# A change to a kernel

A Trainium2 kernel in Tile. Each change is traced through the code before it is run; then its result is given, and at the end why.

## The inputs

From the reference program:

~~~python
D_MODEL = 1024
BATCH = 1
SEQ = 2048
DEPTH = 1
N_MIXERS = 3
HEAD_DIM = 64
N_HEADS = D_MODEL // HEAD_DIM
REL_BUCKETS = 32
REL_MAX_DIST = 2048
Q_BLOCK = 128
LN_EPS = 1e-5
GLA_HEADS = 4
GLA_DK = D_MODEL // 2 // GLA_HEADS
GLA_DV = D_MODEL // GLA_HEADS
GLA_GATE_RANK = 16
GLA_TAU = 16.0
GLA_CHUNK = 64
GLA_IN = 2 * GLA_HEADS * GLA_DK + 2 * GLA_HEADS * GLA_DV + GLA_GATE_RANK
NSA_KV_GROUPS = 4
NSA_Q_PER_KV = N_HEADS // NSA_KV_GROUPS
CMP_LEN = 32
CMP_STRIDE = 16
CMP_HIDDEN = 256
SEL_LEN = 64
SEL_TOP = 16
WIN_LEN = 512
NSA_IN = N_HEADS * HEAD_DIM + 6 * NSA_KV_GROUPS * HEAD_DIM + 3 * N_HEADS
DIL_GROUPS = ((128, 1), (512, 4), (2048, 16))
DIL_IN = len(DIL_GROUPS) * 3 * N_HEADS * HEAD_DIM
D_FF = 2816
CONV_W = 3
DN_ALPHA = (2 * DEPTH) ** 0.25
DN_BETA = (8 * DEPTH) ** -0.25
kernel_name = "hybrid_gla_nsa_dilated_deepnorm"
_drawn_inputs = setup_inputs
def setup_inputs(seed: int = 0) -> dict:
    key = jax.random.key(seed)
    keys = iter(jax.random.split(key, 32))
    def nrm(shape, std):
        return std * jax.random.normal(next(keys), shape, jnp.float32)
    n_a, n_b, n_c = (len(range(m, DEPTH, N_MIXERS)) for m in range(N_MIXERS))
    D = D_MODEL
    hd = N_HEADS * HEAD_DIM
    return {
        'x': nrm((BATCH, SEQ, D), 1.0),
        'c': nrm((BATCH, D), 1.0),
        'rel_table': nrm((REL_BUCKETS, N_HEADS), 0.5),
        'mod_w': nrm((DEPTH, 2, D, 3 * D), 0.5 * D ** -0.5),
        'mod_b': nrm((DEPTH, 2, 3 * D), 0.02),
        'ln_g': 1.0 + nrm((DEPTH, 2, D), 0.02),
        'ln_b': nrm((DEPTH, 2, D), 0.02),
        'gla_w_in': nrm((n_a, D, GLA_IN), D ** -0.5),
        'gla_w_a2': nrm((n_a, GLA_GATE_RANK, GLA_HEADS * GLA_DK), GLA_GATE_RANK ** -0.5),
        'gla_b_a': nrm((n_a, GLA_HEADS * GLA_DK), 0.1),
        'gla_norm_g': 1.0 + nrm((n_a, GLA_DV), 0.02),
        'gla_w_o': nrm((n_a, GLA_HEADS * GLA_DV, D), DN_BETA * (GLA_HEADS * GLA_DV) ** -0.5),
        'nsa_w_in': nrm((n_b, D, NSA_IN), D ** -0.5),
        'nsa_cmp_pe': nrm((n_b, 2, CMP_LEN, HEAD_DIM), 0.1),
        'nsa_cmp_w1': nrm((n_b, 2, CMP_LEN * HEAD_DIM, CMP_HIDDEN), (CMP_LEN * HEAD_DIM) ** -0.5),
        'nsa_cmp_b1': nrm((n_b, 2, CMP_HIDDEN), 0.02),
        'nsa_cmp_w2': nrm((n_b, 2, CMP_HIDDEN, HEAD_DIM), CMP_HIDDEN ** -0.5),
        'nsa_w_o': nrm((n_b, hd, D), DN_BETA * hd ** -0.5),
        'dil_w_in': nrm((n_c, D, DIL_IN), D ** -0.5),
        'dil_w_o': nrm((n_c, hd, D), DN_BETA * hd ** -0.5),
        'ffn_w_up': nrm((DEPTH, D, 2 * D_FF), D ** -0.5),
        'ffn_conv_w': nrm((DEPTH, CONV_W, D_FF), CONV_W ** -0.5),
        'ffn_conv_b': nrm((DEPTH, D_FF), 0.02),
        'ffn_w_down': nrm((DEPTH, D_FF, D), DN_BETA * D_FF ** -0.5),
    }
def setup_inputs(seed=0):
    import zlib
    import numpy as np
    out = dict(_drawn_inputs(seed))
    spreads = {}
    factors = {'gla_b_a': 3.161, 'gla_norm_g': 21.464, 'ffn_conv_b': 8.0}
    for name, (base, spread) in spreads.items():
        noise = np.random.default_rng([zlib.crc32(name.encode()), seed]).standard_normal(out[name].shape)
        drawn = base * np.exp(spread * noise) if base else spread * noise
        out[name] = __import__('jax').numpy.asarray(drawn.astype(out[name].dtype))
    for name, factor in factors.items():
        out[name] = (out[name] * factor).astype(out[name].dtype)
    return out
~~~

## The kernel

This version passes the check below. Parts that the changes do not touch are left out, as marked.

~~~python
from contextlib import ExitStack
import concourse.bass as bass
import concourse.tile as tile
from concourse import mybir
from concourse.masks import make_identity
from concourse._compat import with_exitstack
F32 = mybir.dt.float32
F32R = mybir.dt.float32r
U32 = mybir.dt.uint32
AF = mybir.ActivationFunctionType
ALU = mybir.AluOpType
PSUM = bass.MemoryType.PSUM
DRAM = bass.MemoryType.DRAM
P = 128
D = 1024
S = 2048
KT = D // P
NH = 4
DV = 256
TB = 512
NTB = S // TB
CH = 64
DFF = 2816
NJ = DFF // P
# ... lines 25 to 56 left out
):
    nc = tc.nc
    load = nc.sync.dma_start
    store = nc.sync.dma_start
    const = ctx.enter_context(tc.tile_pool(name="const", bufs=1))
    smp = ctx.enter_context(tc.tile_pool(name="smp", bufs=6))
    rawp = ctx.enter_context(tc.tile_pool(name="rawp", bufs=4))
    hlp = ctx.enter_context(tc.tile_pool(name="hlp", bufs=4))
    t2p = ctx.enter_context(tc.tile_pool(name="t2p", bufs=5))
    zp = ctx.enter_context(tc.tile_pool(name="zp", bufs=4))
    ps = ctx.enter_context(tc.tile_pool(name="ps", bufs=1, space=PSUM))
    dram = ctx.enter_context(tc.tile_pool(name="dram", bufs=1, space=DRAM))
    def order(later, earlier):
        tc.add_manual_dep(later.ins, earlier.ins.name,
                          mybir.DependencyInfo(mybir.DependencyClass.NoSync, mybir.DependencyReason.DATA),
                          reason="issue order")
    def load_later(dst, src):
        order(load(dst, src), stream_loads[-1])
    def psum(tag, bufs=1):
        return ps.tile([P, 512], F32, tag=tag, name="ps_" + tag, bufs=bufs)
    def raw_tile(name="raw"):
        return rawp.tile([P, 1024], F32, tag="raw", name=name)
    def z_tile(name="z"):
        return zp.tile([P, 1024], F32, tag="z", name=name)
# ... lines 81 to 89 left out
    def split(h, l, src, lsrc=None):
        accs["copy"] = nc.scalar.copy(h, src)
        if "last" in accs:
            order(accs["copy"], accs["last"])
        return nc.vector.tensor_tensor(l, src if lsrc is None else lsrc, h.bitcast(F32), op=ALU.subtract)
# ... lines 95 to 98 left out
    stream = []
# ... lines 100 to 105 left out
    accs = {}
    def load_unit():
        src = stream[len(stream_loads)][0]
        raw = src() if callable(src) else raw_tile()
        stream_loads.append(None if callable(src) else load(raw, src))
        loaded.append(raw)
    def issue(n):
        while len(issued) < min(n, len(stream), stop[0]):
# ... lines 114 to 121 left out
            raw = loaded.pop(0)
# ... lines 123 to 163 left out
    cw_sb = const.tile([P, NJ, 3], F32, name="cw_sb")
    cb_sb = const.tile([P, NJ], F32, name="cb_sb")
# ... lines 166 to 174 left out
    wq_d = [dram.tile([P, 2, 1024], F32, name=f"wq_d{n}") for n in range(16)]
# ... lines 176 to 178 left out
    xm1_d = [[dram.tile([P, 1024], F32, name=f"xm1_d{t}_{r}") for r in range(4)] for t in range(NTB)]
# ... lines 180 to 183 left out
    e_d = [[dram.tile([P, 1024], F32, name=f"e_d{t}_{h}") for h in range(NH)] for t in range(NTB)]
    g_d = [[dram.tile([P, 1024], F32, name=f"g_d{t}_{h}") for h in range(NH)] for t in range(NTB)]
    xm2_d = [[dram.tile([P, 2, TB], F32, name=f"xm2_d{t}_{k}") for k in range(4)] for t in range(NTB)]
    G2_d = dram.tile([P, D], F32, name="G2_d")
    def mod_load(t, s, pr, q):
        src = mws[s, 2 * pr:2 * pr + 2, q // 2, :, q % 2 * 512:q % 2 * 512 + 512]
        load(t.rearrange("p (k c) -> p k c", k=2), src.rearrange("k p c -> p k c"))
    def mod_row(raws, dk):
        return raws[dk // 2].rearrange("p (k d c) -> p k d c", k=2, d=2)[:, :, dk % 2]
    def mod_row1(s, pr, raws, after):
        accs[s, pr] = t2p.tile([P, 2, 256], F32, tag="t2", name="macc")
        order(nc.scalar.activation(accs[s, pr], mod_row(raws, 0), AF.Copy, scale=cs[:, 0:1]), after)
    def mod_acc(s):
        return t2p.tile([P, 2, 256], F32, tag="t2", name="macc")
    def mod_cols(s, pr, qs, raws=None, rows=range(KT), seq=None, after=None):
        if raws is None or s == 1:
            raws = {} if raws is None else raws
            for q in qs:
                raws[q] = raw_tile("mraw")
                mod_load(raws[q], s, pr, q)
        for dk in rows:
            if dk // 2 not in qs:
                continue
            wk = mod_row(raws, dk)
            sc = cs[:, dk:dk + 1]
            if dk == 0:
                accs[s, pr] = mod_acc(s)
                i = nc.vector.tensor_scalar(accs[s, pr], wk, sc, None, op0=ALU.mult)
            else:
                acc = accs[s, pr]
                i = nc.vector.scalar_tensor_tensor(acc, wk, sc, acc, op0=ALU.mult, op1=ALU.add)
            if seq is not None:
                seq(i)
            if after is not None:
                order(i, after)
                after = None
            accs["mod"] = i
    def mod_fin(s, pr, pm=None):
        acc = accs.pop((s, pr))
# ... lines 223 to 225 left out
        for c in range(4):
            mm = nc.tensor.matmul(pm[:, c:c + 1], acc[:, c // 2, c % 2 * P:c % 2 * P + P], one,
                                  start=not resumed, stop=True, skip_group_check=resumed)
        return mm, nc.vector.tensor_tensor(md[:, s, 2 * pr:2 * pr + 2], pm[:, 0:4].rearrange("p (k c) -> p k c", k=2),
# ... lines 230 to 238 stand in the diff
        else:
            nc.vector.scalar_tensor_tensor(acc, raw, cs[:, dk:dk + 1], acc, op0=ALU.mult, op1=ALU.add)
    def gate_end(s, gs):
        mb = raw_tile("graw")
        load(mb, mbg[s:s + 1].partition_broadcast(P))
        for hf in range(2):
            pm = psum("w", 4)
            sl = slice(hf * 512, hf * 512 + 512)
            nc.tensor.matmul(pm, ones, gs["acc"][:, sl], start=True, stop=True)
            nc.vector.scalar_tensor_tensor(gs["acc"][:, sl], pm, 1.0, mb[:, sl], op0=ALU.add, op1=ALU.add)
# ... lines 249 to 252 left out
    def x_pre(hf, pr):
        b11, b21, b22, b12 = [(raw_tile if hf == 0 else z_tile)("xp") for _ in range(4)]
# ... lines 255 to 265 left out
    PROD = (0, 1, 5, 4, 6, 3, 2)
    def u_tile(up, name="U"):
        return up.tile([P, 1032], F32, tag="U", name=name, bufs=2)
    def x_stage(up, hf, i):
        raws = []
        for pr in range(2):
            if hf == 0 and i in PROD[:4]:
                r = u_tile(up, "xs")[:, 0:1024]
            else:
                r = z_tile("xs")
# ... lines 276 to 281 left out
    def x_tile(pool, i):
        tag = "xa" if i in PROD[:4] else "xb"
        return pool.tile([P, 2, 1024], F32R, tag=tag, name="xc", bufs=8 if tag == "xa" else 6)
    def x_fill(pool, X, i, raws, tiles=()):
        X[i] = []
        for pr in range(2):
# ... lines 288 to 294 left out
    lo, hi = slice(0, 512), slice(512, 1024)
# ... lines 296 to 299 left out
        return dict(hf=hf, j=j, wu=wu, wg=wg, d2=wh_d[j], d3=ws_d[j])
# ... lines 301 to 322 left out
    def at_unit(u, fn, *a):
        steps.setdefault(u, []).append((fn, a))
# ... lines 325 to 338 left out
    def w_h1(W):
        W["h1"] = hl_tile("h1")
        split(W["h1"][:, 0], W["h1"][:, 1], W["wg"])
# ... lines 342 to 352 left out
    def keep(po, name):
        t = t2p.tile([P, 512], F32, tag="t2", name=name)
        return t, nc.scalar.copy(t, po)
    pad = ctx.enter_context(tc.tile_pool(name="pad", bufs=1, side="right"))
    eps = pad.tile([P, 56], F32, name="eps")
    gp = ctx.enter_context(tc.tile_pool(name="gp", bufs=1, side="right"))
    if True:
        actx, evx, xbx, abx = ExitStack(), ExitStack(), ExitStack(), ExitStack()
        smx = actx.enter_context(tc.tile_pool(name="smx", bufs=1, side="right"))
        evp = evx.enter_context(tc.tile_pool(name="evp", bufs=1, side="right", reuse_waits="tile"))
        xbp = xbx.enter_context(tc.tile_pool(name="xbp", bufs=1, reuse_waits="tile"))
        h3_pool[0] = evp
        xrow = x.rearrange("(t p) d -> t p d", p=P)
        def ev_tile(name):
            return evp.tile([P, 1024], F32, tag="ev", name=name, bufs=4)
        def modulate(r, pr):
            for k in range(2):
                kt = 2 * pr + k
                rk = r[:, k * 512:k * 512 + 512]
                nc.scalar.activation(rk, rk, AF.Identity, bias=md[:, 0, kt, 0:1], scale=md[:, 0, kt, 1:2])
        for n in range(8):
            stream.append((wab[n], None, None, None))
        RAW = {0: 0, 1: 2, 3: 6}
        vraw = {}
        for hf in range(2):
            for i in PROD:
                for u in range(2):
                    src = wab[8 + RAW[i] + u] if i in RAW else wvc_d[i][u]
                    if hf == 0 and i in (0, 1, 5, 4):
                        src = lambda u=u, k={0: 0, 1: 1, 5: 0, 4: 3}[i]: vraw[u][k]
                    stream.append((src, None, None, None))
        V0, R0, V1, R1, B0 = 0, 14, 34, 48, 68
# ... lines 385 to 394 left out
            xr = z_tile("xraw")
# ... lines 396 to 402 left out
        def spin(n, pm, after=None):
            for _ in range(n):
# ... lines 405 to 407 left out
                after = mm
            return after
        def at_decays(u, tb, heads):
            at_unit(u - 2, a3_load, tb)
            at_unit(u, decays, tb, heads)
# ... lines 413 to 420 left out
        mod_cols(0, 0, range(4), start[0][0], [dk for dk in range(KT) if dk not in dict(PE_ROWS)], seq=seq)
# ... lines 422 to 433 left out
        def waw_tile(pool, tag, bufs):
            return pool.tile([P, KT, 128], F32R, tag=tag, name="waw", bufs=bufs)[:, :, 0:96]
        waw_v = waw_d.rearrange("p (k c) -> p k c", k=KT)[:, :, 0:96]
        waw = waw_tile(evp, "h3", 1)
        def make_waw():
            wv = waw.rearrange("p k (r c) -> p k r c", r=3)
            wb = war[:, :, None, :].to_broadcast([P, KT, 3, 16])
            cast = nc.scalar.copy(wv[:, :, :, 0:16], wb)
            order(cast, dve[-1])
            yield cast
            nc.vector.tensor_tensor(wv[:, :, :, 16:32], wb, wv[:, :, :, 0:16].bitcast(F32), op=ALU.subtract)
            store(waw_v, waw.bitcast(F32))
        w2s = smx.tile([96, 512], F32R, name="w2s")
        def make_w2s():
            w2r = t2p.tile([96, 512], F32, tag="t2", name="w2r")
            load(w2r, wa2)
            order(nc.scalar.copy(w2s, w2r), accs["last"])
            nc.vector.tensor_tensor(w2s[64:96], w2r[64:96], w2s[64:96].bitcast(F32), op=ALU.subtract)
        smask = smx.tile([P, TB], F32, name="smask")
        nc.vector.memset(smask, 1.0)
        nc.vector.memset(smask.rearrange("p (c t) -> p c t", t=CH)[:, :, 0:1], 0.0)
        def mod2():
            nc.vector.tensor_tensor(A2, lnc[:, 0], md[:, 1, :, 1], op=ALU.mult)
# ... lines 457 to 463 stand in the diff
        def decays(tb, heads):
            ld = nc.scalar.preload_act_table_set("natural_log_exp_and_others")
            if last_silu:
                order(ld, last_silu[-1])
            if "u3" in accs:
                order(ld, accs["u3"])
            A3 = a3.pop(tb)
            for h in heads:
# ... lines 472 to 474 left out
                az = t2p.tile([P, TB], F32, tag="t2", name="az")
                mn = t2p.tile([P, TB], F32, tag="t2", name="mn")
                nc.scalar.activation(mn, lg, AF.Identity, bias=bah)
                i0 = nc.scalar.activation(az, mn, AF.Abs)
                if h == heads[0]:
                    order(ld, i0)
                nc.vector.tensor_scalar(mn, mn, 0.0, None, op0=ALU.min)
                order(nc.scalar.activation(az, az, AF.Exp, scale=-1.0), ld)
# ... lines 483 to 492 stand in the diff
                    end = kt == KT - 1 and n == len(xs[kt]) - 1
                    nc.tensor.matmul(pa[0:96], w[:, kt], xm[0], start=kt == 0 and n == 0, stop=False)
                    nc.tensor.matmul(pa[0:96], w[:, kt], xm[1], start=False, stop=end)
        def evac_a(pa, tb):
            A3 = t2p.tile([96, TB], F32R, tag="t2", name="A3")
            nc.scalar.copy(A3, pa[0:96])
# ... lines 499 to 505 stand in the diff
            if tb == 2:
                xs = [[X[0][k]] for k in range(4)] + [[X[1][k]] for k in range(4)]
            else:
                xs = [[X[0][k], X[4][k]] for k in range(4)] + [[X[2][k]] for k in range(4)]
            pa = psum("w", 4)
            mm_a(pa, w, xs, range(KT))
            evac_a(pa, tb)
        def x_put(X, i, pr, raw, t=None):
            if t is None:
                t = x_tile(xbp, i)
            if X[i] is None:
                X[i] = [None] * 4
            split(t[:, 0], t[:, 1], raw)
            for k in range(2):
                X[i][2 * pr + k] = t[:, 0, k * 512:k * 512 + 512], t[:, 1, k * 512:k * 512 + 512]
        def s_part(banks, u, xm, lo_last=False):
# ... lines 522 to 542 left out
        def qk_out(tb, h, pq, pk):
            t = raw_tile("qk")
            nc.scalar.copy(t[:, 0:512], pq)
            nc.scalar.copy(t[:, 512:1024], pk)
            store(qk_d[tb][h], t)
        X = [None] * 7
        x1 = []
        def gemm_start():
            banks = [psum("mm", 4) for _ in range(4)]
            pq, pk, pa = psum("w", 4), psum("w", 4), psum("w", 4)
            fw = []
            xm = []
            xt = {}
            def make(pr):
                mm, i = mod_fin(0, pr, pm0 if pr == 0 else None)
                if pr < 2:
                    seq(i)
                if pr == 0:
                    spin(SPIN[1], ps_spin, mm)
                    seq(accs["hl"])
                t = xt[pr] = x_tile(xbp, pr // 2)
                los = []
                for k in range(2):
                    kt = 2 * pr + k
                    sl = slice(k * 512, k * 512 + 512)
                    r = start[pr][1][:, sl]
                    b, a = md[:, 0, kt, 0:1], md[:, 0, kt, 1:2]
                    hi = nc.scalar.activation(t[:, 0, sl], r, AF.Identity, bias=b, scale=a)
# ... lines 571 to 573 left out
                    else:
                        rr = r
                        hi = nc.scalar.activation(r, r, AF.Identity, bias=b, scale=a)
                    los.append((t[:, 0, sl], t[:, 1, sl], rr))
                    xm.append((t[:, 0, sl], t[:, 1, sl]))
                if pr == 1:
                    mod_cols(0, 2, range(4), start[2][0], range(1, 4), seq)
                for th, tl, rr in los:
                    lo = nc.vector.tensor_tensor(tl, rr, th.bitcast(F32), op=ALU.subtract)
# ... lines 583 to 588 left out
            hi, lo = make(0)
# ... lines 590 to 597 left out
            hi = next(decay_w)
            next(decay_w, None)
            for pr in range(4):
# ... lines 601 to 630 left out
                if pr < 3:
                    hi, lo = make(pr + 1)
# ... lines 633 to 677 left out
        def t_first(pr):
            b11, b21, b12, b22 = tok(pr)
            add(nc.vector, b11, b12, b11, SUB)
            x_put(X, 4, pr, b11)
            add(nc.vector, b11, b22, b11, SUB)
            x_put(X, 5, pr, b11)
        def t_6(pr):
            b11, b21, b12, b22 = tok(pr)
            add(nc.vector, b12, b22, b12, SUB)
            x_put(X, 6, pr, b12)
        def t_3(pr):
            b11, b21, b12, b22 = tok(pr)
            add(nc.vector, b21, b21, b11, SUB)
            x_put(X, 3, pr, b21)
# ... lines 692 to 698 stand in the diff
        def v_group(hf, X):
            A = [psum("mm", 4) for _ in range(4)]
            C = p1 = u2 = u3 = None
            def ev_half(name):
                two = [ev_tile(name) for _ in range(2)]
                return [two[t // 2][:, t % 2 * 512:t % 2 * 512 + 512] for t in range(4)]
            for i in PROD:
                if i in (1, 4):
                    C = [psum("w", 4) for _ in range(4)]
# ... lines 708 to 743 left out
        def r_load(hf, h):
            W = dict(hf=0, half=hf, j=h, d2=None, d3=None, wu=raw_tile("wu"), wg=raw_tile("wg"))
# ... lines 746 to 748 left out
        def r_gate(p):
            mmk(p["pa"], w_parts(p["W"], 3), p["X"][3], False)
            done_x(p, 3)
        def r_up(p, after=None):
# ... lines 753 to 764 stand in the diff
            a = nc.scalar.activation(p["r1"], p["r1"], AF.Silu)
            if after is not None:
                order(a, after)
# ... lines 768 to 771 left out
        def x_stage1(i):
            raws = []
            for pr in range(2):
                r = z_tile("xs")
                half_k, b = X_AT[i] if i < 4 else (0, 0)
                load(r, xm1_d[2 + b][2 * half_k + pr] if i < 3 else xt1_d[i][pr])
# ... lines 778 to 786 left out
        def r_iter(W, Wn, prev, X, refill):
# ... lines 788 to 791 left out
            pa = p["pa"] = psum("mm", 4)
            prod(0, pa, True)
            p1, _ = keep(pa, "p1")
# ... lines 795 to 802 left out
            p["r0"] = ev_tile("r0")
# ... lines 804 to 819 left out
            prod(6, pa, False)
            u3, u3i = keep(pa, "u3")
            accs["u3"] = u3i
# ... lines 823 to 834 left out
            w_sums1(rw["W"])
            w_h0(rw["W"])
        def r_first2():
            w_sums2(rw["W"])
            w_h2(rw["W"])
        def r_group(hf, X, XN):
            W, prev = rw["W"], None
            w_h3(W)
            for h in range(NH):
                Wn = r_load(hf, h + 1) if h + 1 < NH else None
                if h + 1 == NH and XN is not None:
                    nexts.extend(PROD)
                    for _ in range(2):
                        x_stage1(nexts.pop(0))
                prev = r_iter(W, Wn, prev, X, XN if h + 1 == NH else None)
                W = Wn
            r_gate(prev)
            r_up(prev)
            r_end(prev)
        def x_prep(pr):
            b11, b12, b21, b22 = [z_tile("xp") for _ in range(4)]
            for r, tb, p in ((b11, 2, pr), (b12, 3, pr), (b22, 3, pr + 2), (b21, 2, pr + 2)):
                load(r, xT[tb, p])
                modulate(r, p)
                store(xm1_d[tb][p], r)
# ... lines 860 to 863 left out
            store(xt1_d[6][pr], b12)
            sub(b22, b22, b11)
# ... lines 866 to 877 stand in the diff
                         (8, t_2, 0), (9, t_2, 1)):
            at_unit(V0 + k, f, pr)
# ... lines 880 to 912 stand in the diff
        at_unit(R0 + 16, lambda: (stop.__setitem__(0, NS["v1"]), issue(NS["v0"] + 1)))
# ... lines 914 to 927 stand in the diff
        at_unit(R1 + 14, lambda: (load_unit(), load_unit()))
        at_unit(R1 + 16, lambda: (stop.__setitem__(0, 1 << 30), issue(NS["v1"] + 1)))
        at_unit(R1 + 18, lambda: issue(NS["v1"] + 2))
        r_group(1, XN1, None)
        assert pos[0] == B0, pos
        xbx.close()
        evx.close()
        ab = abx.enter_context(tc.tile_pool(name="ab", bufs=1, reuse_waits="tile"))
        actp = actx.enter_context(tc.tile_pool(name="actp", bufs=1, side="right", reuse_waits="tile"))
        attm = [ab.tile([P, 2, P], F32, name=f"attm{i}") for i in range(2)]
        for t in attm:
            nc.vector.memset(t, 0.0)
        S32 = ab.tile([P, NH, DV], F32, name="S32")
# ... lines 941 to 951 stand in the diff
            nc.gpsimd.tensor_copy(el[:, 0], ev[:, :, 0, CH - 1])
            nc.gpsimd.tensor_copy(el[:, 2], ev[:, :, 1, CH - 1])
            nc.gpsimd.tensor_tensor(el[:, 1], el[:, 0], el[:, 2], op=ALU.mult)
            Q32 = ab.tile([P, 4, 192], F32, tag="Q32", name="Q32")
# ... lines 956 to 960 left out
            Q = ab.tile([P, 2, 4, 192], F32R, tag="Q", name="Q", bufs=2)
            split(Q[:, 0], Q[:, 1], Q32)
            H["Q"] = Q
            KI32 = t2p.tile([P, TB], F32, tag="t2", name="KI32")
            nc.vector.tensor_tensor(KI32, qk[:, 1], E[:, 1], op=ALU.mult)
            KI = zp.tile([P, 2, 512], F32R, tag="z", name="KI")
            split(KI[:, 0], KI[:, 1], KI32)
            kk = KI32.rearrange("p (s c t) -> p s c t", s=4, c=2)
            d = el[:, 1:3].rearrange("p c s -> p s c")[:, :, :, None].to_broadcast([P, 4, 2, CH])
            nc.vector.tensor_tensor(kk, kk, d, op=ALU.mult)
            H["KI"], H["KK"] = KI, KI32
        def head_v(H):
            H["v"] = []
            for s in range(4):
                v = ab.tile([P, 2, DV], F32R, tag="v", name="v", bufs=6)
                load(v.bitcast(F32), v_d[H["tb"]][s][H["h"] // 2].rearrange("p (n s c) -> p n s c", n=2, s=2)[:, H["h"] % 2])
                H["v"].append(v)
        def head_r(H):
            H["sr"] = ab.tile([P, 2, 512], F32, tag="sr", name="sr", bufs=2)
            load(H["sr"], r_d[H["tb"]][H["h"]].rearrange("p (s c) -> p s c", s=2))
        def head_a(H):
# ... lines 982 to 984 left out
            KTt = zp.tile([P, 2, 512], F32R, tag="z", name="KTt")
            split(KTt[:, 0], KTt[:, 1], pt)
            H["KT"] = KTt
            KI, Q = H["KI"], H["Q"]
            H["at"] = []
            for g in range(2):
                pa = psum("w", 4)
                pav = pa[:, 0:384].rearrange("p (s c) -> p s c", s=2)
# ... lines 993 to 1003 left out
        def head_b(H):
# ... lines 1005 to 1031 left out
        def head_c(H):
            h, v, Q = H["h"], H["v"], H["Q"]
# ... lines 1034 to 1053 left out
        def head_d(H):
# ... lines 1055 to 1061 left out
        def normalise(z, after=None):
# ... lines 1063 to 1073 left out
        def ln1(tb, t, zs, after=None):
            normalise(zs[t], after)
            store(zn_d[tb * 4 + t], zs[t])
        def ln1_out(tb, zs, prs, by_act=False):
            for pr in prs:
                if zs is None:
                    z = z_tile("zc")
                    for t in range(4):
                        load(z[:, t * 256:t * 256 + 256], zn_d[tb * 4 + t][:, pr * 256:pr * 256 + 256])
                for k in range(2):
# ... lines 1084 to 1088 left out
                    xt = t2p.tile([P, TB], F32, tag="t2", name="xt")
                    if by_act:
                        nc.scalar.activation(xt, pt, AF.Identity, bias=B2[:, kt:kt + 1], scale=A2[:, kt:kt + 1])
                    else:
                        nc.vector.tensor_scalar(xt, pt, A2[:, kt:kt + 1], B2[:, kt:kt + 1], op0=ALU.mult, op1=ALU.add)
                    store(xm2_d[tb][pr][:, k], xt)
        operand = {}
        def xg_tile():
            return actp.tile([P, 2, 1024], F32R, tag="xg", name="xg", bufs=5)
# ... lines 1098 to 1105 stand in the diff
                xs.append((t[:, 0, k * 512:k * 512 + 512], t[:, 1, k * 512:k * 512 + 512]))
        zs_of = {}
        def load_z(tb):
            zs = zs_of[tb] = []
            for t in range(4):
                z = z_tile() if tb == NTB - 1 else actp.tile([P, D], F32, tag="zs", name="zs", bufs=4)
                load(z, xrow[tb * 4 + t])
                zs.append(z)
        def q_segment(tb):
            key = "Q", tb
            for ps_ in range(2):
                banks = [psum("mm", 4) for _ in range(4)]
                for u in range(4):
                    s_part(banks, u, operand[key])
# ... lines 1120 to 1124 left out
        def o_segment(tb):
            gated, zs = operand["O", tb], zs_of[tb]
# ... lines 1127 to 1148 left out
        def first_w():
            first["W"] = w_load(0, 0)
            first["x"] = [raw_tile("xs") for pr in range(2)]
            for pr in range(2):
                load(first["x"][pr], xt_d[0][3][pr])
        late_up = {}
        def part_end():
            abx.close()
            late_up["up"] = ctx.enter_context(tc.tile_pool(name="up", bufs=1, reuse_waits="tile"))
            late_up["X0"] = [None] * 7
            for i in PROD[:4]:
                tiles = [x_tile(late_up["up"], i) for pr in range(2)]
                x_fill(late_up["up"], late_up["X0"], i, x_stage(late_up["up"], 0, i), tiles)
        head = []
        for m in range(16):
# ... lines 1164 to 1170 stand in the diff
            for pr in range(4):
                if n == 0:
                    get(key, pr)
                else:
# ... lines 1175 to 1189 stand in the diff
        at_unit(B0 + 47, x_pre, 0, 1)
        at_unit(B0 + 49, first_w)
        at_unit(B0 + 53, lambda: (w_sums1(first["W"]), w_h0(first["W"])))
        at_unit(B0 + 54, lambda: (w_sums2(first["W"]), w_h2(first["W"])))
        for kind, tb in SEG:
            (q_segment if kind == "Q" else o_segment)(tb)
        assert not steps, steps
        zs_last = zs_of[NTB - 1]
        up, X0, XN = late_up["up"], late_up["X0"], [None] * 7
        actx.close()
    ur = ctx.enter_context(tc.tile_pool(name="ur", bufs=1, side="right", reuse_waits="tile"))
    if True:
        h3_pool[0] = ur
        def prod(st, i, po, first):
            mm = mmk(po, w_parts(st["W"], i), st["X"][i], first)
            if st["refill"] is not None:
                x_fill(up if i in PROD[:4] else ur, st["refill"], i, ahead_x.pop(0))
                if len(nextx) > 0:
                    ahead_x.append(x_stage(up, 1, nextx.pop(0)))
            return mm
        def hid_tile(name):
            return ur.tile([P, 512], F32, tag="hid", name=name, bufs=6)
        def conv_a(U, b, j):
            ct = hid_tile("ct")
            o = 512 * b
            nc.scalar.activation(ct, U[:, o + 2:o + 514], AF.Identity, bias=cb_sb[:, j:j + 1], scale=cw_sb[:, j, 2:3])
# ... lines 1216 to 1225 left out
        held = []
# ... lines 1227 to 1282 left out
        def prev_end(p, after):
            silu(p["h1"], after)
# ... lines 1285 to 1287 left out
        def x_halves(i):
            X0[i] = []
            for pr in range(2):
                t = x_tile(ur, i)
                half, b = X_AT[i] if i < 4 else (0, 0)
                for k in range(2):
                    r = hid_tile("xs")
                    load(r, xm2_d[b][2 * half + pr][:, k] if i < 3 else xt_d[0][i][pr][:, k * 512:k * 512 + 512])
                    h = t[:, :, k * 512:k * 512 + 512]
                    accs["crit"] = split(h[:, 0], h[:, 1], r)
# ... lines 1298 to 1303 stand in the diff
        prev = None
        for n in range(2 * NJ):
            hf, j = divmod(n, NJ)
            Wn = w_load((n + 1) // NJ, (n + 1) % NJ) if n + 1 < 2 * NJ else None
            if n == NJ - 2:
                for _ in range(2):
                    ahead_x.append(x_stage(up, 1, nextx.pop(0)))
            st = dict(j=j, hf=hf, W=W, X=X0 if hf == 0 else XN, refill=XN if n == NJ - 1 else None)
            pa = st["pa"] = psum("mm", 4)
            prod(st, 0, pa, True)
            p1, _ = keep(pa, "p1")
            if hf == 1 and j % 2 == 1:
                down_fold(j // 2, G2)
# ... lines 1317 to 1323 left out
            U = st["U"] = u_tile(up)
# ... lines 1325 to 1350 left out
            prod(st, 6, pa, False)
            u3, u3i = keep(pa, "u3")
# ... lines 1353 to 1358 left out
            if hf == 1 and j % 2 == 1:
                down_sums(j // 2)
# ... lines 1361 to 1369 stand in the diff
            for f, *a in todo.pop(n, ()):
                f(*a)
# ... lines 1372 to 1379 left out
    def row(i):
        if i < 2:
            r = gp.tile([P, D], F32, tag="G", name="row0") if i == 0 else ur.tile([P, D], F32, tag="h3", name="row1")
# ... lines 1383 to 1420 left out
    acc, acct = {}, {}
    def init_acc(p, b, t):
# ... lines 1423 to 1428 left out
        acc[p, b, t] = a, smp.tile([P, 4], F32, tag="lsm", name="lsm", bufs=15)
# ... lines 1430 to 1470 left out
    INTO = {0: ("A", 0, 0, False), 1: ("C", 0, 0, True), 4: ("C", 1, 1, False), 5: ("A", 0, 1, False),
# ... lines 1472 to 1476 left out
    for p in range(2):
        bank = {"A": [None] * 4, "C": [None] * 4}
        for i in ORDER:
            kind, b, half, whole = INTO[i]
# ... lines 1481 to 1529 left out
def _layout(i):
# ... lines 1531 to 1548 left out
    for hf in range(2):
# ... lines 1550 to 1557 left out
    return dict(
# ... lines 1559 to 1563 left out
        wab=np.stack(units), wr=np.stack(rs), wa=win[:, 3072:3088].reshape(KT, P, 16).transpose(1, 0, 2),
        wa2=np.concatenate([f(i["gla_w_a2"])[0]] * 6, axis=0), ba=f(i["gla_b_a"])[0].reshape(NH, P).T,
        ng=f(i["gla_norm_g"])[0].reshape(2, P).T, wup=np.stack(ups),
        cw=f(i["ffn_conv_w"])[0].reshape(3, NJ, P).transpose(2, 1, 0), cb=f(i["ffn_conv_b"])[0].reshape(NJ, P).T,
# ... lines 1568 to 1586 left out
~~~

## The check

Each version is built for the chip and then run in the instruction-level simulator with its race detector on. The run must end, and the outputs must be finite and agree with the reference within bounds. A version can fail by a data race, a semaphore race, a deadlock, NaN or inf, wrong values, a read of memory that it has not written, or a refusal by the build. The simulator fills memory that was never written with NaN and refuses most reads of bytes that still belong to an earlier tile. Tile gives a tile its slot at its first write; tiles of one tag take their slots in the order in which the code first writes them, while other ready work may be reordered; a deadlock over slots is found when the kernel is built. The race detector takes semaphore waits and drains, with what follows from them, as order. Queue order serves between TensorE's matmuls and transposes, except in the row-tile case below; on another engine it does not order a compute instruction's write after an earlier compute instruction's read, whatever the distance. It also counts as data races, when nothing orders them, two engines on one PSUM bank and 32-partition quadrant, reads included; two matmuls from different row tiles of one tiling mode into one bank and quadrant; and two Pool instructions in which different Q7 cores both read or both write the same 16 partitions, the cores being counted from each operand's start partition. A wait on an engine's compute instruction covers its earlier compute instructions. Most reads of SBUF or PSUM bytes last written under another tensor's name are refused, padding included.

## Change 1, to the kernel above

~~~diff
--- before.py
+++ after.py
@@ -230,9 +230,9 @@
                                            mbs_sb[:, s, 2 * pr:2 * pr + 2], op=ALU.add)
     def gate_step(s, dk, gs):
         if dk == 0:
-            gs["acc"] = gp.tile([P, D], F32, tag="G", name="G1") if s == 0 else z_tile("gacc")
+            gs["acc"] = gp.tile([P, D], F32, tag="G", name="G")
         acc = gs["acc"]
-        raw = raw_tile("graw")
+        raw = z_tile("graw") if s == 0 else raw_tile("graw")
         load(raw, mwg[s, dk])
         if dk == 0:
             nc.vector.tensor_scalar(acc, raw, cs[:, 0:1], None, op0=ALU.mult)
@@ -457,7 +457,7 @@
             nc.vector.tensor_tensor(B2, lnc[:, 1], md[:, 1, :, 1], op=ALU.mult)
             nc.vector.tensor_tensor(B2, B2, md[:, 1, :, 0], op=ALU.add)
         last_silu, last_exp = [], []
-        a3 = {}
+        a3, edir = {}, {}
         def a3_load(tb):
             a3[tb] = t2p.tile([P, TB], F32R, tag="t2", name="A3")[0:96]
             load(a3[tb].bitcast(F32), a3_d[tb])
@@ -483,10 +483,15 @@
                 nc.scalar.activation(az, az, AF.Ln, bias=1.0)
                 nc.vector.tensor_tensor(mn, mn, az, op=ALU.subtract)
                 nc.vector.tensor_tensor_scan(az, smask, mn, 0.0, op0=ALU.mult, op1=ALU.add)
-                E = raw_tile("E")
+                if tb < 2:
+                    E = raw_tile("E")
+                else:
+                    edir[tb, h] = ab.tile([P, 2, 512], F32, tag="E", name="E")
+                    E = edir[tb, h].rearrange("p s c -> p (s c)")
                 nc.scalar.activation(E[:, 0:512], az, AF.Exp, scale=1.0 / 16.0)
                 last_exp.append(nc.scalar.activation(E[:, 512:1024], az, AF.Exp, scale=-1.0 / 16.0))
-                store(e_d[tb][h], E)
+                if tb < 2:
+                    store(e_d[tb][h], E)
         def mm_a(pa, w, xs, kts):
             for kt in kts:
                 for n, xm in enumerate(xs[kt]):
@@ -499,7 +504,7 @@
             nc.vector.tensor_tensor(A3[32:64], pa[32:64], A3[32:64].bitcast(F32), op=ALU.subtract)
             store(a3_d[tb], A3.bitcast(F32))
         def waw_load():
-            accs["waw"] = waw_tile(rawp, "raw", 4)
+            accs["waw"] = waw_tile(zp, "z", 4)
             load(accs["waw"].bitcast(F32), waw_v)
         def gate_rows(tb, X):
             w = accs.pop("waw")
@@ -692,7 +697,10 @@
         def t_2(pr):
             x_put(X, 2, pr, tok(pr)[3])
         def v_out(tb, t, c, src):
-            vt = rawp.tile([P, 2, 2, DV], F32R, tag="raw", name="vt")
+            if (tb, c) == (0, 0):
+                vt = rawp.tile([P, 2, 2, DV], F32R, tag="raw", name="vt")
+            else:
+                vt = zp.tile([P, 2, 2, DV], F32R, tag="z", name="vt")
             s2 = src.rearrange("p (n c) -> p n c", n=2)
             split(vt[:, :, 0], vt[:, :, 1], s2)
             store(v_d[tb][t][c], vt.bitcast(F32).rearrange("p n s c -> p (n s c)"))
@@ -753,12 +761,15 @@
             mmk(p["pc"], w_parts(p["W"], 2), p["X"][2], False)
             done_x(p, 2)
             add(nc.vector, p["r1"][:, 0:512], p["pc"], p["u2"])
-            a = nc.scalar.activation(p["r0"][:, 512:1024], p["pa"], AF.Silu)
+            if after is None:
+                nc.scalar.copy(p["r0"][:, 512:1024], p["pa"])
+                a = nc.scalar.activation(p["r0"], p["r0"], AF.Silu)
+            else:
+                a = nc.scalar.activation(p["r0"][:, 512:1024], p["pa"], AF.Silu)
+                nc.scalar.activation(p["r0"][:, 0:512], p["r0"][:, 0:512], AF.Silu)
+                order(a, after)
             if last_exp:
                 order(a, last_exp[-1])
-            if after is not None:
-                order(a, after)
-            nc.scalar.activation(p["r0"][:, 0:512], p["r0"][:, 0:512], AF.Silu)
             tb, h = 2 * p["W"]["half"], p["W"]["j"]
             store(r_d[tb][h], p["r0"])
         def r_end(p, after=None):
@@ -866,12 +877,16 @@
             store(xt1_d[5][pr], b22)
             sub(b21, b21, b22)
             store(xt1_d[3][pr], b21)
-        gs1, gs2 = {}, {}
-        def gate2():
-            gate_end(1, gs2)
-            store(G2_d, gs2["acc"])
-            load(cw_sb, cw)
-            load(cb_sb, cb)
+        gs1 = {}
+        def mods(q):
+            if q >= 8 and q % 4 not in held[q // 4]:
+                held[q // 4][q % 4] = z_tile("mraw")
+                mod_load(held[q // 4][q % 4], 1, q // 4, q % 4)
+            mod_cols(1, q // 4, (q % 4,), held[q // 4])
+        early = {}
+        def get_early(pr):
+            r = early[("Q", 1), pr] = z_tile("xraw")
+            load(r, xm1_d[1][pr])
         stop[0] = NS["v0"]
         gemm_start()
         for k, f, pr in ((0, t_first, 1), (1, v_sums2, 0), (2, t_6, 0), (3, t_6, 1), (4, v_sums2, 1), (5, t_3, 0), (6, t_3, 1),
@@ -880,33 +895,36 @@
         at_unit(V0 + 8, r_first, 0)
         at_unit(V0 + 11, r_first1)
         at_unit(V0 + 12, r_first2)
-        at_unit(V0 + 13, waw_load)
+        at_unit(V0 + 11, waw_load)
         at_unit(R0, gate_rows, 1, X)
-        for h in range(NH):
-            at_decays(R0 + 5 * h + 4, 0, (h,))
+        for u, heads in ((4, (0,)), (9, (1,)), (14, (2, 3))):
+            at_decays(R0 + u, 0, heads)
+            at_decays(R1 + u, 1, heads)
         at_unit(R0 + 3, x_prep, 0)
         at_unit(R0 + 8, x_prep, 1)
         XN1 = [None] * 7
         held = [{} for pr in range(4)]
         load(lnc, lncol)
+        load(cw_sb, cw)
+        load(cb_sb, cb)
         for n in range(16):
             u = V1 + 2 + n if n < 8 else R1 + n - 5
-            at_unit(u, lambda q: mod_cols(1, q // 4, (q % 4,), held[q // 4]), n)
+            at_unit(u, mods, n)
             if n % 4 == 3:
                 at_unit(R1 + 2 if n < 8 else u + 2, mod_fin, 1, n // 4)
         at_unit(R1 + 14, mod2)
         at_unit(V1 + 9, r_first, 1)
         at_unit(V1 + 11, r_first1)
         at_unit(V1 + 12, r_first2)
-        at_unit(V1 + 13, waw_load)
+        at_unit(V1 + 11, waw_load)
         at_unit(R1, gate_rows, 2, XN1)
         at_unit(R1 + 4, waw_load)
         at_unit(R1 + 6, gate_rows, 3, XN1)
         for k in range(8):
             at_unit(R1 + 6 + k, gate_step, 0, k, gs1)
         at_unit(R1 + 17, gate_end, 0, gs1)
-        for h in range(NH):
-            at_decays(R1 + 5 * h + 4, 1, (h,))
+        for pr in range(4):
+            at_unit(R1 + 16, get_early, pr)
         v_group(0, X)
         stop[0] = NS["v0"]
         at_unit(R0 + 14, lambda: (load_unit(), load_unit()))
@@ -914,14 +932,13 @@
         at_unit(R0 + 18, lambda: issue(NS["v0"] + 2))
         r_group(0, X, XN1)
         v_group(1, XN1)
-        for n in range(8):
-            stream.append((wab[16 + n], wq_d[n], None, None))
-        for n in range(8):
-            stream.append((None, None, wq_d[n], None))
+        for _ in range(2):
+            for n in range(8):
+                stream.append((wab[16 + n], None, None, None))
         for n in range(8):
             stream.append((wab[24 + n], wq_d[8 + n], None, lambda n=n: gs1["acc"][:, (n // 4) * 512:(n // 4) * 512 + 512]))
         for n in range(8):
-            stream.append((None, None, wq_d[n], None))
+            stream.append((wab[16 + n], None, None, None))
         for _ in range(3):
             for n in range(8):
                 stream.append((None, None, wq_d[8 + n], None))
@@ -941,11 +958,14 @@
         Shl = [None] * NH
         def head_l(H):
             tb, h = H["tb"], H["h"]
-            H["E"] = ab.tile([P, 2, 512], F32, tag="E", name="E")
-            load(H["E"], e_d[tb][h].rearrange("p (s c) -> p s c", s=2))
+            if tb < 2:
+                H["E"] = ab.tile([P, 2, 512], F32, tag="E", name="E")
+                load(H["E"], e_d[tb][h].rearrange("p (s c) -> p s c", s=2))
             H["qk"] = ab.tile([P, 2, 512], F32, tag="qk", name="qk")
             load(H["qk"], qk_d[tb][h].rearrange("p (s c) -> p s c", s=2))
         def head_s(H):
+            if H["tb"] >= 2:
+                H["E"] = edir.pop((H["tb"], H["h"]))
             E, qk = H["E"], H["qk"]
             el = H["el"] = smp.tile([P, 3, 4], F32, tag="el", name="el", bufs=6)
             ev = E[:, 0].rearrange("p (s c t) -> p s c t", s=4, c=2)
@@ -1098,8 +1118,10 @@
         def get(key, pr):
             kind, tb = key
             t = xg_tile()
-            r = raw_tile("xraw")
-            load(r, xm1_d[tb][pr] if kind == "Q" else g_d[tb][pr])
+            r = early.pop((key, pr), None)
+            if r is None:
+                r = raw_tile("xraw")
+                load(r, xm1_d[tb][pr] if kind == "Q" else g_d[tb][pr])
             split(t[:, 0], t[:, 1], r)
             xs = operand.setdefault(key, [])
             for k in range(2):
@@ -1164,7 +1186,9 @@
             H = dict(tb=m // 4, h=m % 4, last=m // 4 == NTB - 1)
             head.append(H)
             u = B0 + 1 + (11 * m) // 4
-            for k, f in ((-1, head_l), (0, head_s), (1, head_a), (1, head_v), (2, head_b), (3, head_r), (3, head_c), (5, head_d)):
+            if m >= 8:
+                at_decays(u - 1, m // 4, (m % 4,))
+            for k, f in ((-1, head_l), (0, head_s), (2, head_a), (2, head_v), (3, head_b), (4, head_r), (4, head_c), (6, head_d)):
                 at_unit(u + k, f, H)
         SEG = (("Q", 1), ("Q", 2), ("O", 0), ("Q", 3), ("O", 1), ("O", 2), ("O", 3))
         for n, key in enumerate(SEG):
@@ -1175,15 +1199,7 @@
                     at_unit(B0 + 8 * n - 4 + pr, get, key, pr)
             if key[0] == "O":
                 at_unit(B0 + 8 * n - 1, load_z, key[1])
-        for h in range(NH):
-            at_decays(B0 + 3 + 3 * h, 2, (h,))
-            at_decays(B0 + 15 + 3 * h, 3, (h,))
-        for k in range(8):
-            at_unit(B0 + 8 + k, gate_step, 1, k, gs2)
-        at_unit(B0 + 18, gate2)
-        at_unit(B0 + 25, ln1_out, 0, None, range(0, 2))
-        at_unit(B0 + 26, ln1_out, 0, None, range(2, 4))
-        for tb, u in ((1, 40), (2, 48)):
+        for tb, u in ((0, 24), (1, 40), (2, 48)):
             at_unit(B0 + u + 1, lambda tb: ln1_out(tb, zs_of[tb], range(0, 2)), tb)
             at_unit(B0 + u + 2, lambda tb: ln1_out(tb, zs_of[tb], range(2, 4)), tb)
         at_unit(B0 + 45, x_pre, 0, 0)
@@ -1298,6 +1314,7 @@
                     X0[i].append((h[:, 0], h[:, 1]))
         x_halves(6)
         w_h3(W)
+        gs2 = {}
         nextx, ahead_x = list(PROD), []
         todo = {3 + pr: [(ln1_out, NTB - 1, None, (pr,), True)] for pr in range(4)}
         todo |= {9: [(x_pre, 1, 0)], 12: [(x_pre, 1, 1)]}
@@ -1361,9 +1378,11 @@
             hid_late()
             if n == 0:
                 x_halves(2)
-            if n == 2:
-                G2 = gp.tile([P, D], F32, tag="G", name="G2")
-                order(load(G2, G2_d), accs["crit"])
+            if 13 <= n < 21:
+                gate_step(1, n - 13, gs2)
+            if n == 21:
+                gate_end(1, gs2)
+                G2 = gs2["acc"]
             if n < 2:
                 for t in (2 * n, 2 * n + 1):
                     ln1(NTB - 1, t, zs_last, accs["crit"] if n == 0 else st["g1i"])
~~~

### Trace

1. The diff, hunk by hunk.
- `gate_step`: both accumulators use tag "G" in `gp`; `graw` moves to tag "z" for s == 0.
- `a3, edir`: a new dictionary.
- `decays`: for tb >= 2, E is an `ab` tile with tag "E", and nothing goes to `e_d`.
- `waw_load`: tag "z" instead of "raw".
- `v_out`: most `vt` tiles take tag "z".
- `r_up`: a copy and one full-width Silu when `after` is None.
- `gate2` is removed; `mods` and `get_early` are added.
- Schedule: `waw_load` at V+11, decays at 4, 9 and 14, `get_early` at R1+16.
- Stream: wab[16+n] is read from the input each time; `wq_d[0..7]` is unused.
- `head_l`/`head_s`: E comes from `edir` for tb >= 2.
- `get`: pops from `early`.
- Heads: a, v, b, r, c and d each move one unit later; decays(m) goes to u-1 for m >= 8.
- ln1_out(0) goes to B0+25 and B0+26 with live `zs`; the second gate moves to FFN n = 13..21.

2. Tag "G", one slot. Could the second accumulator need the slot while the first lives? `gs1["acc"]` is written from R1+6 and read by the stream entries `lambda n=n: gs1["acc"]...`, which belong to the part before the FFN. The second is first written at FFN n = 13 and finished at n = 21. `down_fold` first reads G2 when `hf == 1 and j % 2 == 1`, which is n = 23. `row0` follows the loop. The lifetimes are in sequence. The shape [P, D] is the same, and `cs` has a value throughout.

3. `mods`. For q >= 8 it loads a z tile, then calls `mod_cols(1, ...)`. There, `if raws is None or s == 1` replaces `raws[q]` with a raw tile and loads that again. The z tile is written and never read, so the extra load is waste. The values come from the raw tile, with rows 2q' and 2q'+1 (q' = q % 4), as before.

4. `waw` in tag "z": [P, 8, 128] F32R is 4096 bytes per partition, the same as a z tile. It is written at V0+11 and last read by `gate_rows` at R0 = V0+14. `x_prep`, which takes four z tiles, starts at R0+3. In the second half `waw` spans V1+11..R1 and then R1+4..R1+6, while `mraw` and `graw` only pass through. Three other slots remain. `vt` is split and stored at once, so it also rotates. No hold cycle appears in the printed lines.

5. `get_early` fills all four z slots at R1+16. Does another z tile need a slot before they are read? `gate_step` ends at R1+13, `mods` at R1+10, `gate_end` uses a raw tile, and `x_stage1` does not run since XN is None. At n == 0, `get(key, pr)` reads them before the first unit of B. Head KI tiles start at B0+1. This closes. `xm1_d[1]` is also an old source of the same operand.

6. `r_up` with `after` None: `keep`-style `nc.scalar.copy(p["r0"][:, 512:1024], p["pa"])` reads PSUM on ScalarE, which is legal, and then Silu runs over both halves. The lower half was already the pre-activation, because the old code applied Silu to it as well. The values agree.

7. Tag "E", one slot. u - B0 for m = 0..15 is 1, 3, 6, 9, 12, 14, 17, 20, 23, 25, 28, 31, 34, 36, 39, 42. Decays(m) for m = 8..15 run at 22, 24, 27, 30, 33, 35, 38, 41. `head_s(m-1)` runs at 20, 23, 25, 28, 31, 34, 36, 39. Each earlier reader comes first, and `head_s(m)` comes one unit after its writer. `head_s(8)` at 23 pops edir[2, 0], set at 22. A3 is loaded at 20 from a3_d[2], stored near R1. All of this closes. `ab` exists before B0, and `smx` stays open with `actx`.

8. Stream. Q1 and Q2 consume 16 entries from wab[16+n], O0 consumes 8 scaled entries stored to wq_d[8+n], Q3 consumes 8 of wab[16+n], and O1..O3 consume 24 of wq_d[8+n]. That matches SEG (Q1, Q2, O0, Q3, O1, O2, O3). No read of `wq_d[0..7]` remains.

9. ln1_out(0) at B0+25/26. O0 fills B0+16..23. `load_z(1)` comes at B0+31, so the four `zs` slots are read before they are renewed.

10. Heads one unit later. `get` for key ("O", tb) at `B0 + 8 * n - 4 + pr` reads `g_d[tb][pr]`, which is one tile per head. `head_d` is the last stage of a head, now at u+6.
- O0, n = 2: gets at 12, 13, 14, 15; `head_d` at 7, 9, 12, 15. At 15 the head entry is registered before the get, because the m loop precedes the SEG loop and `at_unit` appends.
- O1, n = 4: gets at 28..31; `head_d` at 18, 20, 23, 26. In order.
- O2, n = 5: gets at 36..39; `head_d` at 29, 31, 34, 37. In order.
- O3, n = 6: gets at 44, 45, 46, 47; `head_d` at 40, 42, 45, 48.

The last pair is out of order. The get of `g_d[3][3]` is at B0+47 and `head_d` of m = 15 is at B0+48. Before the change `head_d` was at 47, the same unit, and ran first by registration.

11. Does `head_d` store `g_d`? Its body is left out. Its neighbours show that `head_r` loads the gate `sr` in the same unit as, and just before, `head_c`, and that `head_d` comes two units later. A store in `head_c` (B0+46) would escape the fault. Since d is the final stage of a head, `head_d` is the likely writer of the gated output, but no printed line proves it.

12. Consequence if so. The load of `g_d[3][3]` is emitted with no earlier write of that DRAM tile, so dependency tracking has nothing to make it wait for. It reads never-written bytes, and the split would carry them into O3. A second tie broke as well: `load_z(3)` at B0+47 takes four z tiles, and `head_d(15)` now follows it. Whether `head_d` needs a z tile is not printed.

13. Ranking. The buffers, stream, E slot and gates close. The one schedule inversion is `get(("O", 3), 3)` at B0+47 ahead of `head_d(15)` at B0+48. It is fixed in trace order and so holds on every schedule, subject to `head_d` being the writer. A slot deadlock from `load_z` is a weaker possibility. The forecast is a read of memory never written.

Verdict before the run: it reads memory that it has not written, or goes out of bounds (chance of passing: 24 in 100).

### Result

The version produced NaN or inf.

~~~text
NonfiniteError: g_d3_3_377 has 131072 nan elements, 100%
~~~

## Trying a fix

Steps 10 to 12 found it: `g_d3_3_377` is `g_d[3][3]`, and its 131072 NaN elements are all 128 × 1024. The repair must put head 15's likely writer, `head_d`, before the get at B0+47; moving only that call leaves O3's operand schedule alone.

~~~diff
--- before.py
+++ after.py
@@ -1189,5 +1189,5 @@
             if m >= 8:
                 at_decays(u - 1, m // 4, (m % 4,))
-            for k, f in ((-1, head_l), (0, head_s), (2, head_a), (2, head_v), (3, head_b), (4, head_r), (4, head_c), (6, head_d)):
+            for k, f in ((-1, head_l), (0, head_s), (2, head_a), (2, head_v), (3, head_b), (4, head_r), (4, head_c), (5 if m == 15 else 6, head_d)):
                 at_unit(u + k, f, H)
         SEG = (("Q", 1), ("Q", 2), ("O", 0), ("Q", 3), ("O", 1), ("O", 2), ("O", 3))
~~~

`head_d` of m = 15 now runs at B0+47, one unit after its `head_c` and, by registration, before both `get(("O", 3), 3)` and `load_z(3)`. The other heads already meet their gets. The gap from `head_c` to `head_d` shrinks to one unit, so a left-out bank or slot could still jam, and a race could have been hidden by the NaN. No new tile is taken, which favours a pass. Chance of passing: 84 in 100.

The patched version passed the check.

The run confirms that `head_d` writes `g_d[3][3]`, which the cause could only call likely, and that one unit after `head_c` is enough for head 15; it was not run on a chip. The patch cures the fault, since the write now precedes the read. It gives up the later `head_d` for one head. The order still rests on registration in a shared unit there, as it does for head 3 at B0+15.

## Why change 1 failed

The deciding rule comes from the code and the result: Tile orders a read only after writes already traced, so a load emitted before its tile's write has no producer to wait for. Before the change, both calls fell in one unit, and the m loop had registered the head first.

A chip would be harmed too: the load would take whatever that DRAM holds in place of the last head's gated output (not run).

The trace in hindsight. The forecast named the right fault; the check reported it as NaN, with which the simulator fills memory that was never written. Step 10 decided it, and its unit numbers recount correctly.

Step 11 rested on a left-out body. The result settles it: a store in `head_c` at B0+46 would have come before the read at B0+47. The patched version, in which only `head_d` of head 15 moved, agrees.

Step 12's doubt about `load_z(3)` ahead of `head_d(15)` is settled by the failed run, not by the patched one, which puts `head_d` first again: a deadlock over slots is found when the kernel is built, and the failed version, with that order, was built and reached the simulator.

To carry over. When pipeline stages shift by a unit in a hand-numbered schedule, recompute for every consumer the producer's last unit, including same-unit ties settled by registration order; a DRAM tile read traced before its write waits for nothing.
